# A change to a kernel

A Trainium2 kernel in Tile. Each change is traced through the code before it is run; then its result is given, and at the end why.

## The reference

~~~python
import jax, jax.numpy as jnp
from jax import lax
import numpy as np
D_MODEL = 2048
BATCH = 1
SEQ = 256
DEPTH = 2
CONV_DIM = D_MODEL // 2
CONV_GROUPS = 8
CONV_GROUP_DIM = CONV_DIM // CONV_GROUPS
CONV_WIDTH = 31
CONV_PAD = (CONV_WIDTH - 1) // 2
SGU_DIM = D_MODEL // 2
SGU_HEADS = 8
SGU_HEAD_DIM = SGU_DIM // SGU_HEADS
CHUNK = 128
IN_DIM = 2 * CONV_DIM + 2 * SGU_DIM
MIX_DIM = CONV_DIM + SGU_DIM
FNET_GROUPS = 8
FNET_GROUP_DIM = D_MODEL // FNET_GROUPS
D_FF = ((8 * D_MODEL + 3 * 256 - 1) // (3 * 256)) * 256
N_EVEN = (DEPTH + 1) // 2
N_ODD = DEPTH // 2
RMS_EPS = 1e-6
LN_EPS = 1e-5
kernel_name = "hybrid_conv_sgu_fnet_encoder"
def rms_norm(x, g):
    xf = x.astype(jnp.float32)
    y = xf * lax.rsqrt(jnp.mean(xf * xf, axis=-1, keepdims=True) + RMS_EPS)
    return (y * g.astype(jnp.float32)).astype(x.dtype)
def layer_norm(x, g, b):
    xf = x.astype(jnp.float32)
    mu = jnp.mean(xf, axis=-1, keepdims=True)
    xc = xf - mu
    y = xc * lax.rsqrt(jnp.mean(xc * xc, axis=-1, keepdims=True) + LN_EPS)
    return (y * g.astype(jnp.float32) + b.astype(jnp.float32)).astype(x.dtype)
def conv_module(z, dw_w, dw_b, ln_g, ln_b):
    a, gate = jnp.split(z, 2, axis=-1)
    y = a * jax.nn.sigmoid(gate)
    y = lax.conv_general_dilated(
        y, dw_w[:, None, :], window_strides=(1,),
        padding=[(CONV_PAD, CONV_PAD)],
        dimension_numbers=("NWC", "WIO", "NWC"),
        feature_group_count=CONV_DIM) + dw_b
    b, s, _ = y.shape
    y = layer_norm(y.reshape(b, s, CONV_GROUPS, CONV_GROUP_DIM),
                   ln_g.reshape(CONV_GROUPS, CONV_GROUP_DIM),
                   ln_b.reshape(CONV_GROUPS, CONV_GROUP_DIM)).reshape(b, s, CONV_DIM)
    return jax.nn.silu(y)
def spatial_gating(z, ln_g, ln_b, w_s, b_s):
    z = jax.nn.gelu(z, approximate=False)
    u, v = jnp.split(z, 2, axis=-1)
    v = layer_norm(v, ln_g, ln_b)
    b, s, _ = v.shape
    v = v.reshape(b, s // CHUNK, CHUNK, SGU_HEADS, SGU_HEAD_DIM)
    mixed = jnp.einsum("hpq,bnqhc->bnphc", w_s, v) + b_s.T[None, None, :, :, None]
    return u * mixed.reshape(b, s, SGU_DIM)
def fourier_mix(h):
    b, s, d = h.shape
    hg = h.astype(jnp.float32).reshape(b, s, FNET_GROUPS, FNET_GROUP_DIM)
    y = jnp.fft.fft2(hg, axes=(1, 3), norm="ortho").real
    return y.reshape(b, s, d).astype(h.dtype)
def swiglu(h, w_gate, w_up, w_down):
    return (jax.nn.silu(h @ w_gate) * (h @ w_up)) @ w_down
def setup_inputs(seed: int = 0) -> dict:
    key = jax.random.key(seed)
    ks = jax.random.split(key, 24)
    f32 = jnp.float32
    def nrm(k, shape, scale):
        return jax.random.normal(k, shape, f32) * scale
    def gain(k, shape):
        return 1.0 + 0.02 * jax.random.normal(k, shape, f32)
    return {
        "x": jax.random.normal(ks[0], (BATCH, SEQ, D_MODEL), f32),
        "mix_norm_g": gain(ks[1], (DEPTH, D_MODEL)),
        "ffn_norm_g": gain(ks[2], (DEPTH, D_MODEL)),
        "final_norm_g": gain(ks[3], (D_MODEL,)),
        "ab_w_in": nrm(ks[4], (N_EVEN, D_MODEL, IN_DIM), D_MODEL ** -0.5),
        "conv_dw_w": nrm(ks[5], (N_EVEN, CONV_WIDTH, CONV_DIM), CONV_WIDTH ** -0.5),
        "conv_dw_b": nrm(ks[6], (N_EVEN, CONV_DIM), 0.02),
        "conv_ln_g": gain(ks[7], (N_EVEN, CONV_DIM)),
        "conv_ln_b": nrm(ks[8], (N_EVEN, CONV_DIM), 0.02),
        "sgu_ln_g": gain(ks[9], (N_EVEN, SGU_DIM)),
        "sgu_ln_b": nrm(ks[10], (N_EVEN, SGU_DIM), 0.02),
        "sgu_w": nrm(ks[11], (N_EVEN, SGU_HEADS, CHUNK, CHUNK), CHUNK ** -0.5),
        "sgu_b": 1.0 + nrm(ks[12], (N_EVEN, SGU_HEADS, CHUNK), 0.01),
        "ab_w_out": nrm(ks[13], (N_EVEN, MIX_DIM, D_MODEL), MIX_DIM ** -0.5),
        "fnet_w_out": nrm(ks[14], (N_ODD, D_MODEL, D_MODEL), D_MODEL ** -0.5),
        "fnet_b_out": nrm(ks[15], (N_ODD, D_MODEL), 0.02),
        "ffn_w_gate": nrm(ks[16], (DEPTH, D_MODEL, D_FF), D_MODEL ** -0.5),
        "ffn_w_up": nrm(ks[17], (DEPTH, D_MODEL, D_FF), D_MODEL ** -0.5),
        "ffn_w_down": nrm(ks[18], (DEPTH, D_FF, D_MODEL), D_FF ** -0.5),
    }
def reference(x, mix_norm_g, ffn_norm_g, final_norm_g, ab_w_in, conv_dw_w,
              conv_dw_b, conv_ln_g, conv_ln_b, sgu_ln_g, sgu_ln_b, sgu_w, sgu_b,
              ab_w_out, fnet_w_out, fnet_b_out, ffn_w_gate, ffn_w_up, ffn_w_down):
    for layer in range(DEPTH):
        h = rms_norm(x, mix_norm_g[layer])
        if layer % 2 == 0:
            i = layer // 2
            z = h @ ab_w_in[i]
            z_conv = z[..., : 2 * CONV_DIM]
            z_sgu = z[..., 2 * CONV_DIM:]
            y_conv = conv_module(z_conv, conv_dw_w[i], conv_dw_b[i],
                                 conv_ln_g[i], conv_ln_b[i])
            y_sgu = spatial_gating(z_sgu, sgu_ln_g[i], sgu_ln_b[i],
                                   sgu_w[i], sgu_b[i])
            x = x + jnp.concatenate([y_conv, y_sgu], axis=-1) @ ab_w_out[i]
        else:
            j = layer // 2
            x = x + fourier_mix(h) @ fnet_w_out[j] + fnet_b_out[j]
        h = rms_norm(x, ffn_norm_g[layer])
        x = x + swiglu(h, ffn_w_gate[layer], ffn_w_up[layer], ffn_w_down[layer])
    return rms_norm(x, final_norm_g)
_first_inputs = setup_inputs
def setup_inputs(seed=0):
    import zlib
    import numpy as np
    out = dict(_first_inputs(seed))
    spreads = {}
    factors = {'mix_norm_g': 2.711,
     'ffn_norm_g': 9.748,
     'final_norm_g': 8.72,
     'conv_dw_b': 16.926,
     'conv_ln_g': 49.16,
     'conv_ln_b': 61.76,
     'sgu_ln_g': 25.252,
     'sgu_ln_b': 25.594,
     'sgu_b': 51.982,
     'fnet_b_out': 32.2}
    for name, (base, spread) in spreads.items():
        noise = np.random.default_rng([zlib.crc32(name.encode()), seed]).standard_normal(out[name].shape)
        drawn = base * np.exp(spread * noise) if base else spread * noise
        out[name] = __import__('jax').numpy.asarray(drawn.astype(out[name].dtype))
    for name, factor in factors.items():
        out[name] = (out[name] * factor).astype(out[name].dtype)
    return out
_narrow_inputs = setup_inputs
def setup_inputs(seed=0):
    out = dict(_narrow_inputs(seed))
    wider = {'final_norm_g': 3.32,
     'conv_ln_g': 7.85,
     'conv_ln_b': 6.52,
     'sgu_ln_g': 5.7,
     'sgu_ln_b': 5.74,
     'sgu_b': 5.8,
     'fnet_w_out': 3.13,
     'fnet_b_out': 8.81}
    for name, times in wider.items():
        mean = out[name].mean()
        out[name] = (mean + times * (out[name] - mean)).astype(out[name].dtype)
    return out
_drawn_inputs = setup_inputs
def setup_inputs(seed=0):
    import zlib
    import numpy as np
    out = dict(_drawn_inputs(seed))
    spreads = {}
    factors = {}
    for name, (base, spread) in spreads.items():
        noise = np.random.default_rng([zlib.crc32(name.encode()), seed]).standard_normal(out[name].shape)
        drawn = base * np.exp(spread * noise) if base else spread * noise
        out[name] = __import__('jax').numpy.asarray(drawn.astype(out[name].dtype))
    for name, factor in factors.items():
        out[name] = (out[name] * factor).astype(out[name].dtype)
    return out
~~~

## The kernel

This version passes the check below. Lines that stand in the diff are not repeated here, as marked.

~~~python
from contextlib import ExitStack
import numpy as np
import concourse.bass as bass
import concourse.tile as tile
from concourse import mybir
from concourse.masks import make_identity
from concourse._compat import with_exitstack
F32 = mybir.dt.float32
F32R = mybir.dt.float32r
AF = mybir.ActivationFunctionType
ALU = mybir.AluOpType
PSUM = bass.MemoryType.PSUM
P = 128
S = 256
NB = S // P
D = 2048
KD = D // P
DFF = 5632
KF = DFF // P
CD = 1024
KC = CD // P
TAPS = 31
PAD = 15
GD = 256
# ... lines 25 to 32 stand in the diff
LN_EPS = 1e-5
_COLS = {}
_n = 0
for _name, _w in (("mix0", KD), ("mix1", KD), ("ffn0", KD), ("ffn1", KD), ("fin", KD),
                  ("dw_b", KC), ("cln_g", KC), ("cln_b", KC), ("fb", KD), ("sg", KC), ("dw", KC * TAPS)):
    _COLS[_name] = (_n, _w)
    _n += _w
NCOL = _n
@with_exitstack
def trunk(ctx, tc, xT, vec, sgu_gb, sgu_bs, sgu_wT, w, dft_c, dft_s, out):
    nc = tc.nc
    pool = lambda name, bufs, **k: ctx.enter_context(tc.tile_pool(name=name, bufs=bufs, **k))
    const = pool("const", 1)
    raws_n = 3
    raws = pool("raws", raws_n)
    wts = pool("wts", 4)
# ... lines 49 to 67 stand in the diff
            lo = wts.tile([P, CH * P], F32R, name="wlo")
            n = CH * P // pieces
            for i in range(pieces):
                c = slice(i * n, (i + 1) * n)
                nc.sync.dma_start(raw[:, c], w[self.loaded][:, c])
                nc.scalar.copy(hi[:, c], raw[:, c])
# ... lines 74 to 89 stand in the diff
                for j in range(CH):
                    yield [t[:, j * P:(j + 1) * P] for t in parts]
    weights = Weights()
    stream = weights.tiles()
    vt = const.tile([P, NCOL], F32, name="vt")
    nc.sync.dma_start(vt, vec)
    def col(name, i):
# ... lines 97 to 114 stand in the diff
    make_identity(nc, ident)
    mhalf = const.tile([P, NB], F32, name="mhalf")
    nc.gpsimd.memset(mhalf, -0.5)
    nozero = const.tile([P, 1], F32, name="nozero")
    nc.gpsimd.memset(nozero, 1.0)
    nc.gpsimd.memset(nozero[0:1, :], 0.0)
    oneD = const.tile([P, NB, NB], F32, name="oneD")
    nc.gpsimd.memset(oneD, 0.0)
    for b in range(NB):
        nc.gpsimd.memset(oneD[:, b, b:b + 1], 1.0 / D)
    oneG = const.tile([P, NB, NB], F32, name="oneG")
    nc.vector.tensor_scalar(oneG, oneD, float(KD), None, op0=ALU.mult)
    oneC = const.tile([P, P], F32, name="oneC")
    nc.gpsimd.memset(oneC, 1.0 / P)
    centre = const.tile([P, P], F32, name="centre")
    nc.gpsimd.tensor_tensor(centre, ident, oneC, op=ALU.subtract)
    ones = const.tile([P, P], F32R, name="ones")
    nc.scalar.activation(ones, oneC, AF.Copy, scale=float(P))
    def product(xs):
        acc = ps.tile([P, 2 * S], F32, name="acc")
        for k, x in enumerate(xs):
            wh, wl = next(stream)
            nc.tensor.matmul(acc, wh, x, start=k == 0, stop=False)
            nc.tensor.matmul(acc[:, :S], wl, x[:, :S], start=False, stop=k == len(xs) - 1)
        return acc
    def products(xs, n):
        accs = [ps.tile([P, 2 * S], F32, name="acc")[:, :S] for _ in range(n)]
        for k, x in enumerate(xs):
            for acc in accs:
                wh, wl = next(stream)
                nc.tensor.matmul(acc, wh, x[:, :S], start=k == 0, stop=False)
                nc.tensor.matmul(acc, wh, x[:, S:], start=False, stop=False)
                nc.tensor.matmul(acc, wl, x[:, :S], start=False, stop=k == len(xs) - 1)
        return accs
# ... lines 149 to 155 stand in the diff
        y = tm(name)
        nc.vector.tensor_add(y, acc[:, :S], t)
        nc.vector.tensor_mul(y, y, scale)
        return y
    def inv_std(means, eps):
        v = small.tile([P, NB], F32, name="is_v", bufs=4)
        nc.vector.tensor_scalar_add(v, means, eps)
        r = small.tile([P, NB], F32, name="is_r", bufs=8)
        nc.gpsimd.tensor_tensor(r, v, mhalf, op=ALU.pow)
        return r
    def add_cols(m, x, one, first, last):
        for b in range(NB):
            nc.tensor.matmul(m[:, :NB], x[:, b * P:(b + 1) * P], one[:, b, :],
                             start=first and b == 0, stop=last and b == NB - 1)
    def along_free(r):
        m = bank()
        for b in range(NB):
# ... lines 173 to 210 stand in the diff
        if bias is None:
            nc.vector.tensor_add(t, acc[:, S:], x)
        else:
            nc.vector.scalar_tensor_tensor(t, acc[:, S:], bias, x, op0=ALU.add, op1=ALU.add)
        nc.vector.tensor_add(x, acc[:, :S], t)
        return x
    def ffn(norm, after, last=False):
        hs = []
        for j in range(KF):
# ... lines 220 to 226 stand in the diff
            nc.scalar.activation(s, g, AF.Sigmoid)
# ... lines 228 to 234 stand in the diff
                acc, = products(hs, 1)
                nc.vector.tensor_add(res[:, m, :], res[:, m, :], acc)
# ... lines 237 to 251 stand in the diff
                wc = col("dw", j * TAPS + 2 * i + f)
                src = y[:, 2 * i + f:2 * i + f + S]
                if i + f == 0:
# ... lines 255 to 363 stand in the diff
        pm = bank()[:, :S]
        for b in range(NB):
            i = 0
            for f, e in ((0, 0), (0, 1), (1, 0)):
# ... lines 368 to 373 stand in the diff
        nc.vector.scalar_tensor_tensor(t.rearrange("p (b c) -> p b c", b=NB),
                                       pm.rearrange("p (b c) -> p b c", b=NB), col("sg", h), xb,
# ... lines 376 to 402 stand in the diff
    dcp = const.tile([P, 2, 2, S], F32R, name="dcp")
    dsr = raws.tile([P, 2, NB, S], F32, name="raw")
    dsp = const.tile([P, 2, NB, 2, S], F32R, name="dsp")
    nc.sync.dma_start(dr, dft_c)
    nc.sync.dma_start(dsr, dft_s)
    nc.scalar.copy(dcp[:, 0], dr)
    nc.vector.tensor_sub(dcp[:, 1], dr, dcp[:, 0].bitcast(F32))
    dcn = op(F32, (P, NB, S))
    nc.vector.tensor_copy(dcn, dsr[:, 0])
    for f in range(2):
        nc.scalar.copy(dsp[:, f, :, 0, :], dsr[:, f])
        nc.vector.tensor_sub(dsp[:, f, :, 1, :], dsr[:, f], dsp[:, f, :, 0, :].bitcast(F32))
    fx = [op() for _ in range(2 * NG)]
    nyq = acts.tile([P, NB, NG], F32, name="nyq")
    def channels(g):
        pf = ps.tile([P, 2 * S], F32, name="acc")
        for b in range(NB):
            o = pf[:, b * S:(b + 1) * S]
            for k in range(2):
                xk = n2.xs[2 * g + k]
                xh, xl = xk[:, b * P:(b + 1) * P], xk[:, S + b * P:S + (b + 1) * P]
                nc.tensor.matmul(o, xh, dcp[:, 0, k], start=k == 0, stop=False)
                nc.tensor.matmul(o, xh, dcp[:, 1, k], start=False, stop=False)
                nc.tensor.matmul(o, xl, dcp[:, 0, k], start=False, stop=k == 1)
        return pf
    def scaled(g, pf):
        ab = [op(shape=(P, NB, S)) for _ in range(2)]
        for b in range(NB):
            o, r = pf[:, b * S:(b + 1) * S], n2.r[:, b:b + 1]
            nc.scalar.activation(ab[0][:, b, :], o, AF.Copy, scale=r)
            nc.vector.scalar_tensor_tensor(ab[1][:, b, :], o, r, ab[0][:, b, :].bitcast(F32),
                                           op0=ALU.mult, op1=ALU.subtract)
# ... lines 435 to 441 stand in the diff
                ah, al = ab[0][:, b, f * P:(f + 1) * P], ab[1][:, b, f * P:(f + 1) * P]
                nc.tensor.matmul(o, ah, dsp[:, f, b, 0, :], start=b == 0, stop=False)
                nc.tensor.matmul(o, ah, dsp[:, f, b, 1, :], start=False, stop=False)
                nc.tensor.matmul(o, al, dsp[:, f, b, 0, :], start=False, stop=b == NB - 1)
        return pq
    def folded(g, pq):
        q = tm("l")
# ... lines 449 to 461 stand in the diff
            abs_.append(scaled(g, pfs[g]))
        if 0 < g <= NG:
            pqs.append(positions(g - 1, abs_[g - 1]))
        if g + LEAD < NG:
            pfs.append(channels(g + LEAD))
        if g > 1:
            folded(g - 2, pqs[g - 2])
    pn = bank()
    for b in range(NB):
        nc.tensor.matmul(pn[:NG, :S], nyq[:, b, :], dcn[:, b, :], start=b == 0, stop=b == NB - 1)
# ... lines 472 to 478 stand in the diff
    for m in range(KD):
        n3.add(m, residual(m, product(fx), col("fb", m)))
    n4 = Norm(None)
    def last(m, x):
# ... lines 483 to 489 stand in the diff
        nc.vector.tensor_mul(o, o, R)
        (nc.sync if i % 2 else nc.scalar).dma_start(out[:, 4 * i:4 * i + 4, :], o)
def _tiles(k, *mats):
    t = np.stack([m.reshape(k, P, -1, P) for m in mats])
    return t.transpose(3, 0, 1, 2, 4).reshape(-1, P, P)
def _side_by_side(w, n):
    k, m = w.shape
    return w.reshape(k // P, P, m // P // n, n, P).transpose(2, 0, 3, 1, 4).reshape(-1, P, P)
def _chunks(tiles):
    return tiles.reshape(-1, CH, P, P).transpose(0, 2, 1, 3).reshape(-1, P, CH * P)
def _cols(v):
    return np.asarray(v).reshape(-1, P).T
def _dft():
    n = np.arange(GD)
    a = 2.0 * np.pi / GD * np.outer(n, n)
    c, s = np.cos(a) / 16.0, np.sin(a) / 16.0
    chan = np.concatenate([c[:, :P + 1], s[:, 1:P]], axis=1)
    to = lambda t: np.ascontiguousarray(t.reshape(2, P, GD).transpose(1, 0, 2)).astype(np.float32)
    return to(chan), np.ascontiguousarray(np.stack([to(c), to(s)], axis=1))
def _layout(x, mix_norm_g, ffn_norm_g, final_norm_g, ab_w_in, conv_dw_w, conv_dw_b, conv_ln_g,
            conv_ln_b, sgu_ln_g, sgu_ln_b, sgu_w, sgu_b, ab_w_out, fnet_w_out, fnet_b_out,
            ffn_w_gate, ffn_w_up, ffn_w_down):
    w = ab_w_in[0]
    pairs = np.stack([w[:, :CD].reshape(D, KC, P), w[:, CD:2 * CD].reshape(D, KC, P)], axis=2)
    pairs = pairs.reshape(D, 2 * CD)
    v = w[:, 3 * CD:].reshape(KD // 2, 2, P, NV, 512).transpose(3, 0, 2, 1, 4).reshape(-1, P, CH * P)
# ... lines 516 to 522 stand in the diff
        if layer:
            ws.append(_chunks(_tiles(KD, fw)))
        ws += [_chunks(_tiles(KD, ffn_w_gate[layer], ffn_w_up[layer])), _chunks(_tiles(KF, ffn_w_down[layer]))]
    vec = np.concatenate(
        [_cols(mix_norm_g[0]), _cols(mix_norm_g[1]), _cols(ffn_norm_g[0]), _cols(ffn_norm_g[1]),
         _cols(final_norm_g), _cols(conv_dw_b[0]), _cols(conv_ln_g[0]), _cols(conv_ln_b[0]),
         _cols(fnet_b_out[0]), _cols(sgu_ln_g[0]),
         conv_dw_w[0].reshape(TAPS, KC, P).transpose(2, 1, 0).reshape(P, KC * TAPS)], axis=1)
    dft_c, dft_s = _dft()
    return dict(
        xT=x[0].T.reshape(KD, P, S).transpose(1, 0, 2), vec=vec,
        sgu_gb=np.stack([sgu_ln_g[0], sgu_ln_b[0]]), sgu_bs=sgu_b[0].reshape(1, -1),
        sgu_wT=sgu_w[0].transpose(2, 0, 1), w=np.concatenate(ws), dft_c=dft_c, dft_s=dft_s)
def kernel(**inputs):
    import concourse.bacc as bacc
    from concourse.bass_utils import run_bass_kernel_spmd
    nc = bacc.Bacc("TRN2", target_bir_lowering=False, num_devices=1)
    arrays, args = {}, []
    for name, a in _layout(**{k: np.asarray(v) for k, v in inputs.items()}).items():
        a = np.ascontiguousarray(a)
        arrays[f"in_{name}"] = a
        args.append(nc.dram_tensor(f"in_{name}", a.shape, mybir.dt.from_np(a.dtype), kind="ExternalInput").ap())
    args.append(nc.dram_tensor("out_0", (P, KD, S), F32, kind="ExternalOutput").ap())
    with tile.TileContext(nc) as tc:
        trunk(tc, *args)
    r = run_bass_kernel_spmd(nc, [arrays], core_ids=[0])
    y = r.results[0]["out_0"]
    return np.ascontiguousarray(y.transpose(1, 0, 2).reshape(D, S).T).reshape(1, S, D)
~~~

## The check

Each version is built for the chip and then run in the instruction-level simulator with its race detector on. The run must end, and the outputs must be finite and agree with the reference within bounds. A version can fail by a data race, a semaphore race, a deadlock, NaN or inf, wrong values, a read of memory that it has not written, or a refusal by the build. The simulator fills memory that was never written with NaN and refuses most reads of bytes that still belong to an earlier tile. Tile gives a tile its slot at its first write; tiles of one tag take their slots in the order in which the code first writes them, while other ready work may be reordered; a deadlock over slots is found when the kernel is built.

## Change 1, to the kernel above

~~~diff
--- before.py
+++ after.py
@@ -25,8 +25,12 @@
 NG = D // GD
 NV = CD // 512
 CH = 8
-AHEAD = 2
-PACE = 1.4
+AHEAD = 3
+BUDGET = 2.0
+DELAY = 3
+GAP = 2
+R_AT = 4
+NMISC = 3
 PAIRS = 12
 NCHUNK = (4 * KD * KC + 2 * KC * KD + KD * KD + 2 * 3 * KD * KF) // CH
 RMS_EPS = 1e-6
@@ -49,19 +53,18 @@
     acts = pool("acts", 1)
     tmp = pool("tmp", 2)
     small = pool("small", 2)
-    ps = pool("ps", 6, space=PSUM)
-    misc = pool("misc", 2, space=PSUM)
+    ps = pool("ps", 8 - NMISC, space=PSUM)
+    misc = pool("misc", NMISC, space=PSUM)
     def op(dt=F32R, shape=(P, 2 * S), name="op"):
         return acts.tile(list(shape), dt, name=name, tag="op", bufs=KF + KD)
     def tm(tag, bufs=2):
         return tmp.tile([P, S], F32, name=tag, tag=tag, bufs=bufs)
     def bank(name="m"):
         return misc.tile([P, 2 * S], F32, name=name, tag="m")
-    later = []
     class Weights:
         def __init__(self):
             self.loaded, self.used, self.ready = 0, 0, []
-            self.pace = self.credit = 0.0
+            self.tick, self.tasks, self.later, self.credit = 0, [], [], 0.0
         def load(self, pieces=1):
             raw = raws.tile([P, CH * P], F32, name="raw")
             hi = wts.tile([P, CH * P], F32R, name="whi")
@@ -74,16 +77,33 @@
                 nc.vector.tensor_sub(lo[:, c], raw[:, c], hi[:, c].bitcast(F32))
             self.loaded += 1
             self.ready.append((hi, lo))
+        def start(self, task, ticks=1):
+            self.tasks.append((self.tick + ticks, task))
+        def step(self):
+            self.credit = min(self.credit, 0.0) + BUDGET
+            due = [x for x in self.tasks if x[0] <= self.tick]
+            self.tasks = [x for x in self.tasks if x[0] > self.tick]
+            for _, task in due:
+                r = next(task, None)
+                if r is not None:
+                    self.credit -= r[1]
+                    self.start(task, r[0])
+            while self.later and self.credit > 0:
+                cost = next(self.later[0], None)
+                if cost is None:
+                    self.later.pop(0)
+                else:
+                    self.credit -= cost
+            self.tick += 1
         def chunk(self):
             while self.loaded < min(self.used + AHEAD + 1, NCHUNK):
                 self.load()
-            self.credit = min(self.credit, 0.0) + self.pace
-            while later and self.credit > 0:
-                cost, step = later.pop(0)
-                step()
-                self.credit -= cost
+            self.step()
             self.used += 1
             return self.ready.pop(0)
+        def drain(self):
+            while self.tasks or self.later:
+                self.step()
         def tiles(self):
             while True:
                 parts = self.chunk()
@@ -97,18 +117,59 @@
         a = _COLS[name][0] + i
         return vt[:, a:a + 1]
     res = acts.tile([P, KD, S], F32, name="res")
-    def part_of_norm(k, x, gain):
-        xs = op()
+    def part_of_norm(xs, k, x, gain):
         g = col(gain, k)
         nc.scalar.activation(xs[:, :S], x, AF.Copy, scale=g)
+        yield
         nc.vector.scalar_tensor_tensor(xs[:, S:], x, g, xs[:, :S].bitcast(F32),
                                        op0=ALU.mult, op1=ALU.subtract)
-        return xs
+    class Norm:
+        def __init__(self, gain):
+            self.gain, self.xs, self.n = gain, [], 0
+            self.acc = acts.tile([P, S], F32, name="ssq")
+        def parts(self, k, x):
+            first, last = self.n == 0, self.n == KD - 1
+            self.n += 1
+            rest = iter(())
+            if self.gain is not None:
+                self.xs.append(op())
+                rest = part_of_norm(self.xs[k], k, x, self.gain)
+                next(rest)
+            sq = self.acc if first else tm("sq")
+            nc.scalar.activation(sq, x, AF.Square)
+            yield
+            for _ in rest:
+                pass
+            if last:
+                self.sq = sq
+            elif not first:
+                nc.vector.tensor_add(self.acc, self.acc, sq)
+        def add(self, k, x):
+            for _ in self.parts(k, x):
+                pass
+        def factors(self, along=True):
+            m = bank()
+            add_cols(m, self.acc, oneD, True, False)
+            add_cols(m, self.sq, oneD, False, True)
+            self.r = inv_std(m[:, :NB], RMS_EPS)
+            yield
+            if along:
+                self.R = acts.tile([P, S], F32, name="nR")
+                nc.scalar.copy(self.R, along_free(self.r))
+    n0 = Norm(None)
+    order = tc.manual_schedule(engines={nc.gpsimd.engine})
+    order.__enter__()
     xs0 = []
     for q in range(KD // 2):
         nc.sync.dma_start(res[:, 2 * q:2 * q + 2, :], xT[:, 2 * q:2 * q + 2, :])
         for k in (2 * q, 2 * q + 1):
-            xs0.append(part_of_norm(k, res[:, k, :], "mix0"))
+            xs0.append(op())
+            rest = part_of_norm(xs0[k], k, res[:, k, :], "mix0")
+            next(rest)
+            squares = n0.parts(k, res[:, k, :])
+            next(squares)
+            next(rest, None)
+            next(squares, None)
         if q % 2 == 0 and q < 2 * raws_n:
             weights.load(pieces=1 if q else 4)
     ident = const.tile([P, P], F32, name="ident")
@@ -149,7 +210,11 @@
     def split(dst, x):
         n = x.shape[-1]
         nc.scalar.copy(dst[:, :n], x)
+        yield
         nc.vector.tensor_sub(dst[:, n:2 * n], x, dst[:, :n].bitcast(F32))
+    def whole_split(dst, x):
+        for _ in split(dst, x):
+            pass
     def joined(acc, name, scale):
         t = tm("l")
         nc.scalar.copy(t, acc[:, S:])
@@ -173,38 +238,6 @@
             nc.tensor.matmul(m[:, b * P:(b + 1) * P], r[:, b:b + 1].broadcast_to([P, P]), ident,
                              start=True, stop=True)
         return m[:, :S]
-    class Norm:
-        def __init__(self, gain, on_pe=False):
-            self.gain, self.xs, self.on_pe, self.n, self.waiting = gain, [None] * KD, on_pe, 0, []
-            self.means = bank() if on_pe else None
-            self.acc = None if on_pe else acts.tile([P, S], F32, name="ssq")
-        def add(self, k, x):
-            if self.gain is not None:
-                self.xs[k] = part_of_norm(k, x, self.gain)
-            self.square(x)
-        def square(self, x):
-            first, last = self.n == 0, self.n == KD - 1
-            self.n += 1
-            if first and not self.on_pe:
-                nc.scalar.activation(self.acc, x, AF.Square)
-                return
-            sq = op(F32, (P, S)) if self.on_pe else tm("sq")
-            nc.scalar.activation(sq, x, AF.Square)
-            if self.on_pe:
-                self.waiting.append((self.means, sq, oneD, first, last))
-                while len(self.waiting) > (0 if last else 2):
-                    add_cols(*self.waiting.pop(0))
-            elif last:
-                self.means = bank()
-                add_cols(self.means, self.acc, oneD, True, False)
-                add_cols(self.means, sq, oneD, False, True)
-            else:
-                nc.vector.tensor_add(self.acc, self.acc, sq)
-        def factors(self, along=True):
-            self.r = inv_std(self.means[:, :NB], RMS_EPS)
-            if along:
-                self.R = acts.tile([P, S], F32, name="nR")
-                nc.scalar.copy(self.R, along_free(self.r))
     def residual(m, acc, bias=None):
         x = res[:, m, :]
         t = tm("l")
@@ -220,7 +253,8 @@
             pg = product(norm.xs)
             pu = product(norm.xs)
             if j == 0:
-                norm.factors()
+                for _ in norm.factors():
+                    pass
             g = joined(pg, "a", norm.R)
             u = joined(pu, "b", norm.R)
             s = tm("s", 1)
@@ -228,7 +262,7 @@
             nc.vector.tensor_mul(g, g, s)
             nc.vector.tensor_mul(g, g, u)
             h = op()
-            split(h, g)
+            whole_split(h, g)
             hs.append(h)
         for m in range(KD):
             if last and m == KD - 1:
@@ -237,15 +271,14 @@
                 after(m, res[:, m, :])
             else:
                 after(m, residual(m, product(hs)))
-    n0 = Norm(None)
-    for k in range(KD):
-        n0.square(res[:, k, :])
-    cs = []
-    def conv_steps(j, y):
-        c = op(F32, (P, S))
-        cs.append(c)
-        n = {}
+    def norm_0():
+        for _ in n0.factors():
+            yield 1, 0.1
+    weights.start(norm_0(), R_AT)
+    cs = [None] * KC
+    def convolution(j, y):
         sums = op(F32)
+        c = cs[j] = sums[:, :S]
         def pair(i):
             t = op(F32) if i else sums
             for f in range(2):
@@ -255,109 +288,140 @@
                     nc.scalar.activation(t[:, :S], src, AF.Identity, scale=wc, bias=col("dw_b", j))
                 else:
                     nc.scalar.activation(t[:, f * S:(f + 1) * S], src, AF.Copy, scale=wc)
-            if i:
-                nc.vector.tensor_add(sums, sums, t)
-            if i == PAIRS - 1:
-                nc.vector.tensor_add(c, sums[:, :S], sums[:, S:])
-        def tap(t):
-            wc = col("dw", j * TAPS + t)
-            nc.vector.scalar_tensor_tensor(c, y[:, t:t + S], wc, c, op0=ALU.mult, op1=ALU.add)
-        def spread():
-            n["c"] = bank()[:, :S]
-            nc.tensor.matmul(n["c"], centre, c, start=True, stop=True)
-            sq = tm("sq")
-            nc.scalar.activation(sq, n["c"], AF.Square)
-            means = bank()
-            add_cols(means, sq, oneG, True, True)
-            n["r"] = inv_std(means[:, :NB], LN_EPS)
-        def norm():
-            r = tm("l")
-            nc.scalar.copy(r, along_free(n["r"]))
-            nc.vector.tensor_mul(c, n["c"], r)
-        taps = [(0.6, lambda i=i: pair(i)) for i in range(PAIRS)]
-        taps += [(0.4, lambda t=t: tap(t)) for t in range(2 * PAIRS, TAPS)]
-        return taps, (0.1, spread), (0.4, norm)
-    pending = []
+            return t
+        pair(0)
+        after = pair(1)
+        taps = list(range(2 * PAIRS, TAPS))
+        share = len(taps) / (PAIRS - 1)
+        for i in range(1, PAIRS):
+            t = after
+            if i + 1 < PAIRS:
+                after = pair(i + 1)
+            n = int(i * share + 1e-6) - int((i - 1) * share + 1e-6)
+            for k in taps[:n]:
+                nc.vector.scalar_tensor_tensor(c, y[:, k:k + S], col("dw", j * TAPS + k), c,
+                                               op0=ALU.mult, op1=ALU.add)
+                yield 0.4
+            del taps[:n]
+            nc.vector.tensor_add(sums, sums, t)
+            yield 0.6
+        nc.vector.tensor_add(c, c, sums[:, S:])
+        weights.start(group_norm(j), DELAY)
+        yield 0.34
+    def group_norm(j):
+        c = cs[j]
+        m = bank()[:, :S]
+        nc.tensor.matmul(m, centre, c, start=True, stop=True)
+        sq = tm("sq")
+        nc.scalar.activation(sq, m, AF.Square)
+        yield GAP, 0.0
+        means = bank()
+        add_cols(means, sq, oneG, True, True)
+        r = inv_std(means[:, :NB], LN_EPS)
+        yield GAP, 0.1
+        R = tm("l")
+        nc.scalar.copy(R, along_free(r))
+        yield GAP, 0.0
+        nc.vector.tensor_mul(c, m, R)
+        if gated:
+            weights.start(swish(j))
+        else:
+            normed.append(j)
+        yield 1, 0.34
+    normed, gated = [], []
     def convolve(j, a, g):
         ga = tm("b")
         nc.vector.tensor_mul(ga, g, n0.R)
         nc.scalar.activation(ga, ga, AF.Sigmoid)
         aa = tm("a")
         nc.vector.tensor_mul(aa, a, n0.R)
-        y = op(F32, (P, S + 2 * PAD))
-        nc.gpsimd.memset(y[:, :PAD], 0.0)
-        nc.gpsimd.memset(y[:, PAD + S:], 0.0)
+        y = ys[j]
+        yield 1, 0.67
         nc.vector.tensor_mul(y[:, PAD:PAD + S], aa, ga)
-        taps, spread, norm = conv_steps(j, y)
-        if pending:
-            taps.insert(8, pending.pop())
-        later.extend(taps + [spread])
-        pending.append(norm)
+        weights.later.append(convolution(j, y))
+        yield 1, 0.34
+    ys = []
     for j in range(KC):
-        ag = products(xs0, 2)
-        if j == 0:
-            n0.factors()
-        weights.pace = PACE
-        convolve(j, *ag)
-    later.append(pending.pop())
+        ys.append(op(F32, (P, S + 2 * PAD)))
+        nc.gpsimd.memset(ys[j][:, :PAD], 0.0)
+        nc.gpsimd.memset(ys[j][:, PAD + S:], 0.0)
+    def conv_in(js):
+        for j in js:
+            ag = products(xs0, 2)
+            weights.start(convolve(j, *ag), 1 if j else R_AT - 1)
     vs = [[[op() for _ in range(NV)] for _ in range(2)] for _ in range(NB)]
     vg = [[op(F32) for _ in range(NV)] for _ in range(NB)]
     st = small.tile([P, NB, NV, 6], F32, name="bnst")
-    for nb in range(NV):
-        accs = [ps.tile([P, 2 * S], F32, name="acc") for _ in range(NB)]
-        for k in range(KD):
-            if k % 2 == 0:
-                parts = weights.chunk()
-            wh, wl = [t[:, (k % 2) * 512:(k % 2) * 512 + 512] for t in parts]
-            xk = xs0[k]
-            for b in range(NB):
-                xh, xl = xk[:, b * P:(b + 1) * P], xk[:, S + b * P:S + (b + 1) * P]
-                nc.tensor.matmul(accs[b], xh, wh, start=k == 0, stop=False)
-                nc.tensor.matmul(accs[b], xh, wl, start=False, stop=False)
-                nc.tensor.matmul(accs[b], xl, wh, start=False, stop=k == KD - 1)
+    def gate_norm(nb, accs):
         for b in range(NB):
             nc.scalar.activation(vg[b][nb], accs[b], AF.Gelu, scale=n0.r[:, b:b + 1])
+        yield GAP, 0.0
+        for b in range(NB):
             nc.vector.bn_stats(st[:, b, nb, :], vg[b][nb])
-    wsr = raws.tile([P, KC, P], F32, name="raw")
-    nc.sync.dma_start(wsr, sgu_wT)
+        yield 1, 1.2
+        if nb < NV - 1:
+            return
+        mv = small.tile([P, NB, 2], F32, name="bnmv")
+        for b in range(NB):
+            nc.vector.bn_aggr(mv[:, b, :], st[:, b, :, :])
+        rv = inv_std(mv[:, :, 1], LN_EPS)
+        off = small.tile([P, NB], F32, name="off")
+        yield 1, 0.3
+        nc.vector.scalar_tensor_tensor(off, mv[:, :, 0], -1.0, rv, op0=ALU.mult, op1=ALU.mult)
+        for b in range(NB):
+            for n in range(NV):
+                v = vg[b][n]
+                nc.scalar.activation(v, v, AF.Identity, scale=rv[:, b:b + 1], bias=off[:, b:b + 1])
+                nc.scalar.copy(vs[b][0][n], v)
+                yield GAP, 0.1
+                nc.vector.tensor_sub(vs[b][1][n], v, vs[b][0][n].bitcast(F32))
+    def gate_in():
+        for nb in range(NV):
+            accs = [ps.tile([P, 2 * S], F32, name="acc") for _ in range(NB)]
+            for k in range(KD):
+                if k % 2 == 0:
+                    parts = weights.chunk()
+                wh, wl = [t[:, (k % 2) * 512:(k % 2) * 512 + 512] for t in parts]
+                xk = xs0[k]
+                for b in range(NB):
+                    xh, xl = xk[:, b * P:(b + 1) * P], xk[:, S + b * P:S + (b + 1) * P]
+                    nc.tensor.matmul(accs[b], xh, wh, start=k == 0, stop=False)
+                    nc.tensor.matmul(accs[b], xh, wl, start=False, stop=False)
+                    nc.tensor.matmul(accs[b], xl, wh, start=False, stop=k == KD - 1)
+            weights.start(gate_norm(nb, accs))
     wsp = [op(shape=(P, 2, 2, P)) for _ in range(KC // 2)]
-    bias_l, bias_r = [[op(F32)[:2, :] for _ in range(2)] for _ in range(2)]
-    for i in range(2):
-        nc.gpsimd.memset(bias_l[i], 1.0)
-        nc.scalar.dma_start(bias_l[i][0:1, :], sgu_gb[1:2, i * 512:(i + 1) * 512])
-        nc.scalar.dma_start(bias_r[i][1:2, :], sgu_bs[:, i * 512:(i + 1) * 512])
-    for i in range(KC // 2):
-        wi = wsr[:, 2 * i:2 * i + 2, :]
-        nc.scalar.copy(wsp[i][:, :, 0, :], wi)
-        nc.vector.tensor_sub(wsp[i][:, :, 1, :], wi, wsp[i][:, :, 0, :].bitcast(F32))
-        rs = bank()
-        for f in range(2):
-            nc.tensor.matmul(rs[0:1, :S], ones[:, 0:1], wsp[i][:, :, f, :], start=f == 0, stop=f == 1)
-        nc.scalar.copy(bias_r[i // 2][0:1, i % 2 * S:(i % 2 + 1) * S], rs[0:1, :S])
     bx = []
-    for i in range(2):
-        m = bank()
-        for h in range(4):
-            c = slice(h * P, (h + 1) * P)
-            nc.tensor.matmul(m[:, c], bias_l[i][:, c], bias_r[i][:, c], start=True, stop=True)
-        t = op(F32)
-        nc.scalar.copy(t, m)
-        bx.append(t)
-    mv = small.tile([P, NB, 2], F32, name="bnmv")
-    for b in range(NB):
-        nc.vector.bn_aggr(mv[:, b, :], st[:, b, :, :])
-    rv = inv_std(mv[:, :, 1], LN_EPS)
-    off = small.tile([P, NB], F32, name="off")
-    nc.vector.scalar_tensor_tensor(off, mv[:, :, 0], -1.0, rv, op0=ALU.mult, op1=ALU.mult)
-    for b in range(NB):
-        for n in range(NV):
-            v = vg[b][n]
-            nc.scalar.activation(v, v, AF.Identity, scale=rv[:, b:b + 1], bias=off[:, b:b + 1])
-            nc.scalar.copy(vs[b][0][n], v)
-            nc.vector.tensor_sub(vs[b][1][n], v, vs[b][0][n].bitcast(F32))
+    def mixing_weights():
+        raw = [op(F32, (P, 4, P)) for _ in range(2)]
+        bias_l, bias_r = [[op(F32)[:2, :] for _ in range(2)] for _ in range(2)]
+        for i in range(2):
+            nc.sync.dma_start(raw[i], sgu_wT[:, 4 * i:4 * i + 4, :])
+            nc.gpsimd.memset(bias_l[i], 1.0)
+            nc.sync.dma_start(bias_l[i][0:1, :], sgu_gb[1:2, i * 512:(i + 1) * 512])
+            nc.sync.dma_start(bias_r[i][1:2, :], sgu_bs[:, i * 512:(i + 1) * 512])
+        yield 2, 0.0
+        for i in range(KC // 2):
+            wi = raw[i // 2][:, i % 2 * 2:i % 2 * 2 + 2, :]
+            nc.scalar.copy(wsp[i][:, :, 0, :], wi)
+            yield GAP, 0.0
+            nc.vector.tensor_sub(wsp[i][:, :, 1, :], wi, wsp[i][:, :, 0, :].bitcast(F32))
+            yield DELAY, 0.34
+            rs = bank()
+            for f in range(2):
+                nc.tensor.matmul(rs[0:1, :S], ones[:, 0:1], wsp[i][:, :, f, :], start=f == 0, stop=f == 1)
+            nc.scalar.copy(bias_r[i // 2][0:1, i % 2 * S:(i % 2 + 1) * S], rs[0:1, :S])
+        yield DELAY, 0.0
+        for i in range(2):
+            m = bank()
+            for h in range(4):
+                c = slice(h * P, (h + 1) * P)
+                nc.tensor.matmul(m[:, c], bias_l[i][:, c], bias_r[i][:, c], start=True, stop=True)
+            t = op(F32)
+            nc.scalar.copy(t, m)
+            bx.append(t)
+            yield GAP, 0.0
     mix = [None] * (2 * KC)
-    for h in range(KC):
-        pu, = products(xs0, 1)
+    def gate(h, pu):
         u = tm("b")
         nc.vector.tensor_mul(u, pu, n0.R)
         nc.scalar.activation(u, u, AF.Gelu)
@@ -368,6 +432,7 @@
                 nc.tensor.matmul(pm[:, b * P:(b + 1) * P], vs[b][f][h // 4][:, h % 4 * P:(h % 4 + 1) * P],
                                  wsp[h // 2][:, h % 2, e, :], start=i == 0, stop=i == 2)
                 i += 1
+        yield 1, 0.34
         t = tm("a")
         xb = bx[h // 4][:, h % 4 * P:(h % 4 + 1) * P]
         xb = xb.rearrange("p (o c) -> p o c", o=1).broadcast_to([P, NB, P])
@@ -376,27 +441,58 @@
                                        op0=ALU.mult, op1=ALU.add)
         nc.vector.tensor_mul(t, t, u)
         mix[KC + h] = op()
-        split(mix[KC + h], t)
+        halves = split(mix[KC + h], t)
+        next(halves)
+        yield 1, 0.74
+        next(halves, None)
+        if h == KC - 1:
+            gated.append(True)
+            for i in range(len(normed)):
+                weights.start(swish(normed.pop(0)), i)
+        yield 1, 0.34
     def swish(j):
         c = cs[j]
-        sg = tm("s", 1)
+        sg = tm("b")
         nc.scalar.activation(sg, c, AF.Sigmoid, bias=col("cln_b", j), scale=col("cln_g", j))
         nc.scalar.activation(c, c, AF.Identity, bias=col("cln_b", j), scale=col("cln_g", j))
+        yield GAP, 0.0
         nc.vector.tensor_mul(c, c, sg)
         mix[j] = op()
-        split(mix[j], c)
-    later.extend([(0.7, lambda j=j: swish(j)) for j in range(KC)])
+        halves = split(mix[j], c)
+        next(halves)
+        yield 1, 0.34
+        next(halves, None)
+        yield 1, 0.34
+    conv_in(range(2))
+    weights.start(mixing_weights())
+    conv_in(range(2, 6))
+    gate_in()
+    conv_in(range(6, KC))
+    for h in range(KC):
+        pu, = products(xs0, 1)
+        weights.start(gate(h, pu))
+    def add_to(m, acc, norm=None):
+        x = res[:, m, :]
+        nc.vector.tensor_add(x, x, acc)
+        if norm:
+            rest = norm.parts(m, x)
+            next(rest)
+        yield 1, 0.34
+        if norm:
+            next(rest, None)
+            yield 1, 0.74
+    while mix[2 * KC - 1] is None or not gated:
+        weights.step()
     for m in range(KD):
         acc, = products(mix[KC:], 1)
-        nc.vector.tensor_add(res[:, m, :], res[:, m, :], acc)
-    for _, step in later:
-        step()
-    del later[:]
+        weights.start(add_to(m, acc))
+    weights.drain()
     n1 = Norm("ffn0")
     for m in range(KD):
         acc, = products(mix[:KC], 1)
-        nc.vector.tensor_add(res[:, m, :], res[:, m, :], acc)
-        n1.add(m, res[:, m, :])
+        weights.start(add_to(m, acc, n1))
+    weights.drain()
+    order.__exit__(None, None, None)
     n2 = Norm("mix1")
     ffn(n1, n2.add)
     dr = raws.tile([P, 2, S], F32, name="raw")
@@ -435,7 +531,7 @@
             nc.scalar.activation(nyq[:, b, g:g + 1], o[:, P:P + 1], AF.Copy, scale=r)
         return ab
     def positions(g, ab):
-        pq = ps.tile([P, 2 * S], F32, name="acc")
+        pq = bank()
         for f in range(2):
             o = pq[:, f * S:(f + 1) * S]
             for b in range(NB):
@@ -449,13 +545,14 @@
         nc.scalar.activation(q, pq[:, S:], AF.Copy, scale=nozero)
         y = tm("a")
         nc.vector.tensor_sub(y, pq[:, :S], q)
-        split(fx[g], y)
+        whole_split(fx[g], y)
         y = tm("a")
         nc.vector.tensor_add(y, pq[:, :S], q)
-        split(fx[NG + g], y)
+        whole_split(fx[NG + g], y)
     LEAD = 4
     pfs = [channels(g) for g in range(LEAD)]
-    n2.factors(along=False)
+    for _ in n2.factors(along=False):
+        pass
     abs_, pqs = [], []
     for g in range(NG + 2):
         if g < NG:
@@ -472,7 +569,7 @@
     ny = tm("b")[:NG, :]
     nc.scalar.copy(ny, pn[:NG, :S])
     nys = op()[:NG, :]
-    split(nys, ny)
+    whole_split(nys, ny)
     for g in range(NG):
         nc.sync.dma_start(fx[NG + g][0:1, :].bitcast(F32), nys[g:g + 1, :].bitcast(F32))
     n3 = Norm("ffn1")
@@ -483,7 +580,8 @@
         n4.add(m, x)
         nc.scalar.activation(x, x, AF.Copy, scale=col("fin", m))
     ffn(n3, last, last=True)
-    n4.factors(along=False)
+    for _ in n4.factors(along=False):
+        pass
     R = along_free(n4.r).rearrange("p (o s) -> p o s", o=1).broadcast_to([P, 4, S])
     for i in range(4):
         o = res[:, 4 * i:4 * i + 4, :]
@@ -516,7 +614,8 @@
     fw = fnet_w_out[0].reshape(NG, GD, D)
     rows = np.concatenate([[P], np.arange(GD - 1, P, -1)])
     fw = np.concatenate([fw[:, :P].reshape(-1, D), fw[:, rows].reshape(-1, D)], axis=0)
-    ws = [_chunks(_side_by_side(pairs, 2)), v,
+    pairs = _chunks(_side_by_side(pairs, 2))
+    ws = [pairs[:24], v, pairs[24:],
           _chunks(_tiles(KD, w[:, 2 * CD:3 * CD])), _chunks(_tiles(KC, ab_w_out[0, CD:])),
           _chunks(_tiles(KC, ab_w_out[0, :CD]))]
     for layer in range(2):
~~~

### Trace

1. Hunks in order.
- Constants: `AHEAD` 2 to 3, `BUDGET`, `DELAY`, `GAP`, `R_AT`, `NMISC`.
- PSUM: `ps` 6 to 5 banks, `misc` 2 to 3.
- `Weights` gains `tick`, `tasks`, `later`, `step`, `drain`.
- `part_of_norm`, `split` and `Norm` become generators; `n0` squares move into the load loop, inside `manual_schedule` for gpsimd.
- Convolution keeps `c` in `sums[:, :S]`; `group_norm`, `convolve`, `gate_norm`, `mixing_weights`, `gate`, `swish`, `add_to` become timed tasks.
- `wsr` leaves `raws` for two `op` tiles; bias DMAs move to sync.
- `positions` uses `bank()`. Host side, `v` sits between `pairs[:24]` and `pairs[24:]`.

2. PSUM total: 5 + 3 = 8 tiles of 2 KiB, exactly the 8 banks per partition in the Trainium skill's PSUM page. This closes.

3. Weight ring. `while self.loaded < min(self.used + AHEAD + 1, NCHUNK)` with `wts` at 4. At used = 0, three tiles are preloaded (q = 0, 2, 4) and one more makes 4. At used = 1, chunk 4 takes chunk 0's slot, and all of chunk 0's matmuls are already written. Middle and last trips are alike, with a cap at NCHUNK. It fits with no slack needed.

4. Weight order. `products(xs0, 2)` takes 32 tiles, 4 chunks per j. Six j's use 24 chunks, `gate_in` takes 2 × 8 = 16, two j's take 8. The array gives 24, 16, 8. The `stream` generator stands on a chunk boundary at 24, so direct `weights.chunk()` calls steal no half-read chunk. Order agrees.

5. Who writes `n0.r` and `n0.R` before use? `weights.start(norm_0(), R_AT)` is due at tick 4. j = 0 uses ticks 0 to 3; step 4 makes `r`, step 5 makes `R`. `convolve(0)` is started at tick 4 with 3, due 7. `convolve(1)` is due 9. `self.acc` and `self.sq` are complete after the load loop, since k = 15 sets `self.sq`. `oneD` and `mhalf` exist before any step runs. Defined before read.

6. Acc slots, 5. j = 0 accs are read at tick 7, j = 2 accs first written in tick 8's chunk; j = 1 accs are read at 9. At most 4 live. `gate_in`: nb = 0 accs read at 33, nb = 1 accs written from 32, 4 live. `add_to` is due two steps later, so 3 accs live. `LEAD` = 4 channels: `scaled(g)` precedes `channels(g + 4)`, so 4 live. It fits.

7. Can gate 0 read `vs` before it is written? `gate_norm(1)` starts at tick 40, due 41: gelu 41, `bn_stats` 43, aggregate 44, first activation 45, subtractions at 47, 49, 51, 53 for (b, n) = (0,0), (0,1), (1,0), (1,1). Gate 0's products use ticks 48 and 49, and it is due 51. It reads n = 0 for both b, so the (1,0) subtraction at tick 51 matters. `gate_norm` was appended during step 49, gate 0 after it; the list filter keeps order, so `due` runs the subtraction first. Gate 4, the first to read n = 1, is due at 59. The margin is zero ticks but the write comes first in code.

8. `wsp` and `bx`. `mixing_weights` is due 9; copies at 11, 16, 21, 26; the last `rs` at 31; `bx` at 34 and 36. The gate reads them from 51. Row 0 of `bias_l` is a DMA over a memset and tracked; row 0 of `bias_r` comes from four half-width copies, row 1 by DMA. Both matmul rows are covered.

9. Convolution arithmetic. Pairs cover taps 0 to 23. `share` = 7/11; n sums to int(7.000001) = 7, so taps 24 to 30 each run once. Trip i = 1 adds pair 1 after issuing pair 2; i = 11 adds pair 11. The last read is `y[:, 30:286]`, width 286. Then `c += sums[:, S:]`. `y`'s centre is written before `later.append`, its pads by the early memsets. The sum is complete.

10. Does `misc` at 3 cycle? `group_norm` holds `m` for 6 ticks (centre, +2, +4, +6). One convolution costs about 9.7 against 2.0 per tick, so groups start about 5 ticks apart or more: two `m` overlap briefly. A gate's `pm` lives one tick. `rs` transients end at 31, before gates. When an old `m` overlaps a new one, its `R` copy was already issued at +4, so its releasing multiply waits on no new bank. In `positions`, g − 1 and g − 2 hold two banks. No cycle.

11. Temporaries at 2. `sq` in `add_to`: the first part of m + 1 runs before the second part of m, so `sq` m and m + 1 are live; m is then added before m + 2 is written. Two live, equal to the limit. `b` in `swish`: started one tick apart with `GAP` 2, sg 2 may come beside sg 0; sg 0's reader needs only already issued activations, so any stall ends. `a` and `l` live one or two ticks.

12. `op` slots, 60. Around tick 47: `xs0` 16, `ys` 2, sums 7, t 2, `vs` 8, `vg` 4, `wsp` 4, `bx` 2 = 45. In the FFN 16 + 44 = 60, all older `op` tiles having had their last reader before. Fits.

13. Are all `mix` entries set? The wait loop runs until gate 7's last part at tick 67 appends `gated`. Groups finished earlier sit in `normed` and are started there; later ones start `swish` themselves. `weights.drain()` empties both lists before `mix[:KC]` is read. `n1.sq` is set before `factors` since a second drain runs. Complete.

14. gpsimd in code order: memsets, then `pow` calls in the order of their inputs. `is_r` at 8 holds `n0.r`, `rv` and one or two group values. The pinned order asks for nothing written later in code. What `manual_schedule` does beyond its name is not printed, so nothing rests on it.

15. PSUM flags: `positions` has two successive groups in one bank; the second `start` clears bits only, as the Trainium skill's PSUM page states, and the first half is already finished. Tasks inserted mid-accumulation write other banks.

16. Weighing: no read precedes its write, no slot cycle appears, and the sums are the same. The riskiest new access is gate 0's read of `vs[1][1][0]` at tick 51, closed by the order-preserving `due = [x for x in self.tasks if x[0] <= self.tick]`. The forecast is that it passes.

Verdict before the run: it passes the check (chance of passing: 87 in 100).

### Result

The version passed the check.

## Why change 1 passed

A near version gave wrong values:

~~~text
output 0 (1, 256, 2048): relative error 7.631e-01 (under 2e-2 is asked for); farthest at (0, 253, 1583): 13.688477516174316 for -24.118316650390625
~~~

From that version to this one (the hunks that bear on the fault; 13 others are left out):

~~~diff
--- before.py
+++ after.py
@@ -609,5 +615,6 @@
     rows = np.concatenate([[P], np.arange(GD - 1, P, -1)])
     fw = np.concatenate([fw[:, :P].reshape(-1, D), fw[:, rows].reshape(-1, D)], axis=0)
-    ws = [_chunks(_side_by_side(pairs, 2)), v,
+    pairs = _chunks(_side_by_side(pairs, 2))
+    ws = [pairs[:24], v, pairs[24:],
           _chunks(_tiles(KD, w[:, 2 * CD:3 * CD])), _chunks(_tiles(KC, ab_w_out[0, CD:])),
           _chunks(_tiles(KC, ab_w_out[0, :CD]))]
~~~

The change reorders weight consumption, and nothing in the kernel checks which matrix a chunk holds: every chunk is [P, CH * P]. `products(xs0, 2)` uses 32 tiles, 4 chunks per j. So `conv_in(range(2))` and `conv_in(range(2, 6))` take chunks 0 to 23, `gate_in()` takes 16, and `conv_in(range(6, KC))` takes 8. The host line `ws = [pairs[:24], v, pairs[24:],` supplies exactly that order. The deciding rule comes from the code: the order of `w` must equal the order of `chunk()` calls.

The near version kept `ws = [_chunks(_side_by_side(pairs, 2)), v,` while the one printed hunk touches none of those calls, and the 13 others are given as not bearing on the fault. Its `gate_in` therefore received `pairs[24:32]` for nb = 0 and `v[0:8]` for nb = 1, and conv groups 6 and 7 received `v[8:16]`. Both orders total 48 chunks, so the stream was back in step afterwards. Every shape matched and every byte had been written, so no race, NaN or refusal arose, only finite wrong sums. That fits relative error 7.631e-01. A version with only the `ws` hunk changed was not run. In the earlier passing kernel all of `pairs` preceded `v` on both sides.

On a chip. No chip run of this version is shown, and a pass in the simulator leaves that open.

The trace in hindsight. The forecast was right. Step 4 decided it: 24, 16 and 8 chunks on both sides, with the generator on a chunk boundary.

Step 6, "so 3 accs live", is false: `add_to` for m reads its acc in the step that precedes the first matmul of m + 2, so 2 are live.

Step 11, "started one tick apart", is false for the first two: `start` with i = 0 and with i = 1 from inside a step both fall due in the next step. Swish 2 and 3 also come before the multiply of swish 0, so four `sg` writes precede the first reader in code.

Step 14, "memsets, then `pow` calls", is not exact: `mixing_weights` writes its `bias_l` memsets in step 9, after the `pow` of `n0.r` in step 4. They wait on nothing written later, so its conclusion stands.

The result settles the doubts about slot cycles in steps 10 and 11 for the build.

To carry over. When a change reorders calls that draw from one shared weight stream, count the chunks each call takes and match them segment by segment against the host-side concatenation. Equal shapes and an equal total hide a swap.
